# A change to a kernel

A Trainium2 kernel in raw Bass. Each change is traced through the code before it is run; then its result is given, and at the end why.

## The inputs

From the reference program:

~~~python
D_MODEL = 1024
BATCH = 1
SEQ = 512
DEPTH = 2
RMS_EPS = 1e-6
LN_EPS = 1e-5
MIX_WIDTH = D_MODEL
POOL_WIDTH = MIX_WIDTH // 2
POOL_WINDOWS = (2, 4, 8, 16)
POOL_GROUPS = len(POOL_WINDOWS)
POOL_GROUP_DIM = POOL_WIDTH // POOL_GROUPS
SSM_WIDTH = MIX_WIDTH - POOL_WIDTH
SSM_GROUP_DIM = 16
SSM_GROUPS = SSM_WIDTH // SSM_GROUP_DIM
SSM_STATE = 64
DT_MIN = 0.001
DT_MAX = 0.1
CONV_CHANNELS = D_MODEL
CONV_KERNEL = 31
N_EVEN = (DEPTH + 1) // 2
N_ODD = DEPTH // 2
HEAD_DIM = 64
D_FF = 2816
ROPE_THETA = 10000.0
NORM_EPS = 1e-6
NEG_INF = -1e30
A_HEADS = 4
A_VDIM = 2 * HEAD_DIM
A_OUT = A_HEADS * A_VDIM
A_QBLOCK = 128
A_SIZES = (2 * A_HEADS * HEAD_DIM, 2 * A_HEADS * HEAD_DIM, A_OUT)
A_COLS = sum(A_SIZES)
B_HEADS = 8
B_DIM = B_HEADS * HEAD_DIM
B_W_RANK = 64
B_A_RANK = 64
B_G_RANK = 128
B_GN_EPS = 64e-5
B_SIZES = (B_DIM, B_DIM, B_DIM, B_W_RANK, B_A_RANK, B_G_RANK)
B_COLS = sum(B_SIZES)
AB_COLS = A_COLS + B_COLS
C_HEADS = 8
C_KV_GROUPS = 2
CMP_BLOCK = 32
def setup_inputs(seed=0):
    out = dict(first_inputs(seed))
    for name, value in second_inputs(seed + 1).items():
        if name != "x":
            out[name + "_2"] = value
    return out
def setup_inputs(seed=0):
    import zlib
    import numpy as np
    out = dict(_drawn_inputs(seed))
    spreads = {}
    factors = {'ssm_a_re': 64.0,
     'conv_ln_b': 4.896,
     'ffa_norm_2': 4.165,
     'ffb_norm_2': 5.979,
     'diff_subln_2': 21.805,
     'rwkv_a0_2': 3.754,
     'rwkv_kk_2': 5.02,
     'rwkv_ka_2': 2.889,
     'rwkv_lnw_2': 33.538,
     'rwkv_lnb_2': 34.207,
     'nsa_pe_k_2': 64.0,
     'nsa_pe_v_2': 34.576,
     'mlstm_conv_b_2': 64.0,
     'mlstm_ig_b_2': 64.0,
     'mlstm_norm_2': 64.0,
     'final_norm_2': 7.474,
     'ssm_b_re': 2.973,
     'ssm_b_im': 2.998,
     'ssm_c_re': 2.967,
     'ssm_c_im': 2.964,
     'cd_w_in_2': 4.65,
     'cd_w_out_2': 3.624,
     'nsa_w1_k_2': 8.0,
     'nsa_w2_k_2': 8.0,
     'nsa_w1_v_2': 5.131,
     'nsa_w2_v_2': 3.847,
     'mlstm_conv_w_2': 8.0,
     'mlstm_fg_b_2': 8.0}
    for name, (base, spread) in spreads.items():
        noise = np.random.default_rng([zlib.crc32(name.encode()), seed]).standard_normal(out[name].shape)
        drawn = base * np.exp(spread * noise) if base else spread * noise
        out[name] = jnp.asarray(drawn.astype(out[name].dtype))
    for name, factor in factors.items():
        out[name] = (out[name] * factor).astype(out[name].dtype)
    return out
~~~

## The kernel

This version passes the check below. Parts that the changes do not touch are left out, as marked.

~~~python
from contextlib import ExitStack
import math
import numpy as np
import concourse.bass as bass
from concourse import mybir
F32 = mybir.dt.float32
FR = mybir.dt.float32r
I32 = mybir.dt.int32
ACT = mybir.ActivationFunctionType
ALU = mybir.AluOpType
AX = mybir.AxisListType.X
MUL, ADD, SUB, MAX, MIN = ALU.mult, ALU.add, ALU.subtract, ALU.max, ALU.min
P = 128
T = 512
NT = T // P
# ... lines 16 to 44 left out
class Count:
    def __init__(self, sem):
        self.sem, self.n, self.value = sem, 0, {}
    def up(self, *names, by=1):
        self.n += by
        for name in names:
            self.value[name] = self.n
        return self.sem, by
    def also(self, *names):
        for name in names:
            self.value[name] = self.n
# ... lines 56 to 66 left out
    def wait_ge(self, sem, value):
        if value > self.met.get(sem.name, 0):
            self.met[sem.name] = value
            self.e.wait_ge(sem, value)
class Done:
    def then_inc(self, sem, by):
        return self
class Counting:
    def wait_ge(self, sem, value):
        return None
# ... lines 77 to 82 left out
    def activation(self, out, in_, func, bias=0.0, scale=1.0, accum_out=None):
        return Done()
    def tensor_tensor(self, out, a, b, op):
        return Done()
    def tensor_scalar(self, out, a, s0, s1, op0, op1=None):
        return Done()
    def scalar_tensor_tensor(self, out, in0, scalar, in1, op0, op1):
        return Done()
    def tensor_copy(self, out, a):
        return Done()
    def memset(self, out, value):
        return Done()
# ... lines 95 to 100 left out
class Pair:
    def __init__(self, hi, lo):
        self.hf, self.h = hi
        self.lf, self.l = lo
    def part(self, f):
        return Pair((f(self.hf), f(self.h)), (f(self.lf), f(self.l)))
    def cols(self, a, n):
        return self.part(lambda z: z[:, a:a + n])
class Kernel:
    def __init__(self, nc, io, ctx):
        self.nc, self.io = nc, io
        def sem(name):
            return ctx.enter_context(nc.semaphore(name))
# ... lines 114 to 121 left out
        self.total = 53215 - NCOL - NCONST - 160
        mem = self.mem = ctx.enter_context(nc.sbuf_tensor("mem", [P, self.total], F32))
# ... lines 124 to 133 left out
        at = 12288
# ... lines 135 to 141 left out
        self.sq, self.ss, self.rstd = self.nb[0:2], self.nb[2], self.nb[3]
# ... lines 143 to 145 left out
        self.area = at + 16
        self.weights, self.first = weight_order(io)
        self.even, self.odd, self.hidden, self.ab, self.cd = Even(self), Odd(self), Hidden(self), Ab(self), Cd(self)
        self.restart(Guess)
    def restart(self, kind):
        old = self.counts if kind is Count else None
        self.counts = {}
        for name, s in [*zip("PVAG", self.sems), *self.dma_sems.items()]:
# ... lines 154 to 156 left out
        self.P, self.V, self.A, self.G = (self.counts[n] for n in "PVAG")
        if kind is Guess:
            self.bank = {}
        self.held, self.cycle, self.at = {}, list(range(8)), 0
# ... lines 161 to 167 left out
    def pairs(self, a, b, k, n=T):
        return [Pair(self.split(a + i * n, n), self.split(b + i * n, n)) for i in range(k)]
    def pc(self, name, i=0, n=1):
        return self.prm[:, COL[name] + i:COL[name] + i + n]
    def cc(self, name, i=0, n=None):
        n = dict(CONSTS)[name] if n is None else n
        return self.cst[:, CC[name] + i:CC[name] + i + n]
    def acc(self, *name):
        return self.ps[:, self.bank.get(name if len(name) > 1 else name[0], 0), :]
# ... lines 177 to 179 left out
    def take(self, w, name, emptied_by, bank=None):
        if bank is None:
            bank = self.cycle[self.at % len(self.cycle)]
            self.at += 1
        if bank in self.held:
            count, last = self.held[bank]
            w.wait_ge(*count[last])
        self.held[bank] = (emptied_by, name)
        self.bank[name] = bank
        return self.ps[:, bank, :]
# ... lines 190 to 193 left out
class Area:
    def __init__(self, K, top=0):
        self.K, self.top = K, top
    def flat(self, n):
        a = self.K.area + self.top
        self.top += n
        assert a + n <= self.K.total, (a + n, self.K.total)
        return self.K.mem[:, a:a + n]
    def tiles(self, k, n=T):
        return self.flat(k * n).rearrange("p (k n) -> p k n", k=k)
    def pairs(self, k, n=T):
        a = self.K.area + self.top
        self.flat(2 * k * n)
        return self.K.pairs(a, a + k * n, k, n)
def weight_order(io):
    out, first = [], {}
# ... lines 210 to 216 left out
    first[0] = len(out)
# ... lines 218 to 221 left out
    first[1] = len(out)
# ... lines 223 to 227 left out
        first[s] = len(out)
# ... lines 229 to 236 left out
    first[4] = len(out)
# ... lines 238 to 244 left out
    first[7] = len(out)
# ... lines 246 to 258 left out
def b(ap, shape, at):
    return ap.unsqueeze(at).to_broadcast(shape)
def mm(e, out, l, r, start, stop):
    return e.matmul(out, l, r, start=start, stop=stop, skip_group_check=True)
def mm3(e, out, l, r, start, stop):
    mm(e, out, l.h, r.h, start, False)
    mm(e, out, l.h, r.l, False, False)
    return mm(e, out, l.l, r.h, False, stop)
# ... lines 267 to 269 left out
def tt(w, out, a, b, op, *names):
    w.wait_ge(*w.own.now)
    w.e.tensor_tensor(out, a, b, op).then_inc(*w.own.up(*names))
def ts(w, out, a, s0, s1, op0, op1, *names):
    w.wait_ge(*w.own.now)
    if op1 is None:
        w.e.tensor_scalar(out, a, s0, None, op0).then_inc(*w.own.up(*names))
    else:
        w.e.tensor_scalar(out, a, s0, s1, op0, op1).then_inc(*w.own.up(*names))
def stt(w, out, a, s, b, op0, op1, *names):
    w.wait_ge(*w.own.now)
    w.e.scalar_tensor_tensor(out=out, in0=a, scalar=s, in1=b, op0=op0, op1=op1).then_inc(*w.own.up(*names))
# ... lines 282 to 287 left out
def memset(w, out, value, *names):
    w.wait_ge(*w.own.now)
    w.e.memset(out, value).then_inc(*w.own.up(*names))
# ... lines 291 to 296 left out
def act(w, out, a, func, *names, bias=0.0, scale=1.0, accum_out=None):
    w.wait_ge(*w.own.now)
    if accum_out is None:
        w.e.activation(out, a, func, bias=bias, scale=scale).then_inc(*w.own.up(*names))
    else:
        w.e.activation(out, a, func, bias=bias, scale=scale, accum_out=accum_out).then_inc(*w.own.up(*names))
def weights_hi(K, w, upto):
    K_A = K.A
    while K.made_hi < min(upto, len(K.weights)):
        c = K.made_hi
        n = K.weights[c][1]
        w.wait_ge(*K.counts[f"raw{c % NR}"][c])
        if c >= NH:
            w.wait_ge(*K.P["w", c - NH])
        w.e.activation(K.wts[c % NH].h[:, 0:n], K.raws[c % NR][:, 0:n], ACT.Copy).then_inc(*K_A.up(("w", c)))
        K.made_hi += 1
def weights_lo(K, w, upto):
    while K.made_lo_v < min(upto, len(K.weights)):
        c = K.made_lo_v
        n, gpsimd = K.weights[c][1:]
        if not gpsimd:
            t = K.wts[c % NH].cols(0, n)
            w.wait_ge(*K.A["w", c])
            w.e.tensor_tensor(t.l, K.raws[c % NR][:, 0:n], t.hf, SUB).then_inc(*K.V.up(("w", c)))
        K.made_lo_v += 1
def weights_lo_gpsimd(K, w, upto):
    while K.made_lo_g < min(upto, len(K.weights)):
        c = K.made_lo_g
        n, gpsimd = K.weights[c][1:]
        if gpsimd:
            t = K.wts[c % NH].cols(0, n)
            w.wait_ge(*K.A["w", c])
            w.e.tensor_tensor(t.l, K.raws[c % NR][:, 0:n], t.hf, SUB).then_inc(*K.G.up(("w", c)))
        K.made_lo_g += 1
def next_weights(K, w):
    c = K.next_weight
# ... lines 333 to 340 stand in the diff
            per = min(8, kt - k0)
            for k in range(k0, k0 + per):
                count, event = ready(k)
                w.wait_ge(*count[event])
                done = mm3(w.e, acc, ap.cols((k - k0) * P, P), xs[k], k == 0, k == kt - 1)
            ends = [(name, o)] if k == kt - 1 else []
            done.then_inc(*K.P.up(("w", c), *ends))
        yield o
def linear_tok(K, w, name, n, xs, ready, emptied_by):
    accs = [K.take(w, (name, t), emptied_by) for t in range(NT)]
    for k0 in range(0, 8, 2):
        c, ap = next_weights(K, w)
        for k in (k0, k0 + 1):
            count, event = ready(k)
            w.wait_ge(*count[event])
            for t in range(NT):
                done = mm3(w.e, accs[t][:, 0:n], xs[k].cols(t * P, P), ap.cols((k - k0) * n, n), k == 0, k == 7)
        ends = [(name, t) for t in range(NT)] if k0 == 6 else []
        done.then_inc(*K.P.up(("w", c), *ends))
def barrier(K, w, stage):
    for count in (K.P, K.V, K.A, K.G):
        w.wait_ge(*count["end", stage])
def square_scalar(K, w, s, k, ss, sq, scale=1.0):
    if k > 2:
        w.wait_ge(*K.G["ss", s, k - 2])
    w.e.activation(sq[k % 2] if k else ss, K.x[:, k, :], ACT.Square, scale=scale).then_inc(*K.A.up(("sq", s, k)))
def square_gpsimd(K, w, s, k, ss, sq):
    if k:
        w.wait_ge(*K.A["sq", s, k])
        w.wait_ge(*K.G.now)
        w.e.tensor_tensor(ss, ss, sq[k % 2], ADD).then_inc(*K.G.up(("ss", s, k)))
def gained_scalar(K, w, s, k, gain):
    w.e.activation(K.h[k].h, K.x[:, k, :], ACT.Copy, scale=gain(k)).then_inc(*K.A.up(("h", s, k)))
def gained_vector(K, w, s, k, gain):
    w.wait_ge(*K.A["h", s, k])
    w.e.scalar_tensor_tensor(out=K.h[k].l, in0=K.x[:, k, :], scalar=gain(k), in1=K.h[k].hf, op0=MUL,
                             op1=SUB).then_inc(*K.V.up(("h", s, k)))
def norm_tensor(K, w, s, ss):
    acc = K.take(w, ("ms", s), K.V)
    w.wait_ge(*K.G["ss", s, 7])
    mm(w.e, acc, K.cc("ones"), ss, True, True).then_inc(*K.P.up(("ms", s)))
def norm_columns_tensor(K, w, s):
    acc = K.take(w, ("msT", s), K.V)
    for t in range(NT):
        done = mm(w.e, acc[:, t:t + 1], K.ss[:, t * P:(t + 1) * P], K.cc("ones", 0, 1), True, True)
    done.then_inc(*K.P.up(("msT", s)))
def rstd_vector(K, w, name, out, acc, scale, eps):
    w.wait_ge(*K.P[name])
    w.wait_ge(*K.V.now)
    w.e.tensor_scalar(out, acc, scale, eps, MUL, ADD).then_inc(*K.V.up(name))
    w.wait_ge(*K.V.now)
    w.e.reciprocal(out, out).then_inc(*K.V.up(("inverse", name)))
def rstd_scalar(K, w, name, out):
    w.wait_ge(*K.V["inverse", name])
    w.e.activation(out, out, ACT.Sqrt).then_inc(*K.A.up(("rstd", name)))
def enter_vector(K, w, s, columns=False):
    weights_lo(K, w, K.first[s] + 3)
    rstd_vector(K, w, ("ms", s), K.rstd, K.acc("ms", s), 1.0 / 1024, 1e-6)
    if columns:
        rstd_vector(K, w, ("msT", s), K.rT, K.acc("msT", s)[:, 0:4], 1.0 / 1024, 1e-6)
    w.wait_ge(*K.A["rstd", ("ms", s)])
def enter_scalar(K, w, s, columns=False):
    weights_hi(K, w, K.first[s] + 3)
    rstd_scalar(K, w, ("ms", s), K.rstd)
    if columns:
        rstd_scalar(K, w, ("msT", s), K.rT)
def final_vector(K, w, s, gain):
    rstd_vector(K, w, ("ms", s), K.rstd, K.acc("ms", s), 1.0 / 1024, 1e-6)
    w.wait_ge(*K.A["rstd", ("ms", s)])
    for k in range(8):
        w.e.scalar_tensor_tensor(out=K.x[:, k, :], in0=K.x[:, k, :], scalar=gain(k), in1=K.rstd, op0=MUL,
                                 op1=MUL).then_inc(*K.V.up(("final", s, k)))
def parts_scalar(K, w, name, srcs, dst, after):
    for k, (a, d) in enumerate(zip(srcs, dst)):
        w.wait_ge(*after(k))
        w.e.activation(d.h, a, ACT.Copy).then_inc(*K.A.up((name, k)))
def parts_vector(K, w, name, srcs, dst):
# ... lines 418 to 425 stand in the diff
        if o < 8:
            weights_lo(K, w, chunks(o) + 3)
            w.wait_ge(*K.P[("x", s), o])
            acc = K.acc(("x", s), o)
            if factor is None:
                w.e.tensor_tensor(K.x[:, o, :], acc, K.x[:, o, :], ADD).then_inc(*K.V.up((("x", s), o)))
            else:
                w.e.scalar_tensor_tensor(out=K.x[:, o, :], in0=acc, scalar=factor, in1=K.x[:, o, :], op0=MUL,
                                         op1=ADD).then_inc(*K.V.up((("x", s), o)))
        if o and gain is not None:
            gained_vector(K, w, nxt, o - 1, gain)
def out_scalar(K, w, s, chunks, nxt, gain):
    for o in range(8):
        weights_hi(K, w, chunks(o) + 3)
# ... lines 440 to 442 left out
        square_scalar(K, w, nxt, o, K.ss, K.sq)
# ... lines 444 to 451 left out
        at = K.area + m.top
# ... lines 453 to 459 left out
        self.y2 = K.pairs(at, at + 8 * T, 8)
        self.C = m.flat(9 * 512).rearrange("p (g d h) -> p g d h", g=NG, d=9)
        at = K.area + m.top
# ... lines 463 to 475 left out
        self.dt, self.mag, self.co, self.si, self.angle, self.turn = self.v[0], self.v[1], self.v[2], self.v[3], \
# ... lines 477 to 491 left out
def even_tensor(K, w):
    E, e = K.even, w.e
# ... lines 494 to 498 left out
    zed = linear(K, w, "even_z", 8, 8, K.h, h_ready, K.V)
# ... lines 500 to 504 left out
        acc = K.take(w, ("InT", n), K.A)
# ... lines 506 to 511 left out
    accs = [K.take(w, ("lags", i), K.A) for i in range(2)]
    for g in range(NG):
        q, a = g % 4, g // 4
        done = mm(e, accs[a // 4][32 * q:32 * q + 32, a % 4 * P:a % 4 * P + P],
                  E.In[:, g, 0:2, :].rearrange("p d h -> p (d h)"),
                  E.C[:, g, 0:8, :].rearrange("p d h -> p (d h)"), True, True)
# ... lines 518 to 531 left out
        acc = K.take(w, ("mixed", o), K.V)
# ... lines 533 to 536 left out
    for _ in linear(K, w, "even_val", 4, 4, E.us2, us_ready, K.V):
        pass
    for _ in linear(K, w, "even_gate", 4, 4, E.us2, us_ready, K.A):
        pass
    out_tensor(K, w, 0, E.y2, 8, lambda k: (K.V, ("even_y2", k)))
def state_in_tensor(K, w, tl):
    E, e = K.even, w.e
# ... lines 544 to 547 left out
    for i in range(8):
        g, cols = 8 * tl + i, slice(64 * i, 64 * i + 64)
        mm(e, straight[:, cols], E.InT[:, g, :], E.u[:, g, :], True, True)
        mm(e, crossed[0:64, cols], E.InT[:, g, 64:128], E.u[:, g, :], True, True)
        done = mm(e, crossed[64:128, cols], E.InT[:, g, 0:64], E.u[:, g, :], True, True)
    done.then_inc(*K.P.up(("arrived", tl), ("exchanged", tl)))
def state_out_tensor(K, w, tl):
    E, e = K.even, w.e
    acc = K.take(w, ("s5", tl), K.A)
# ... lines 557 to 561 left out
        done = mm(e, acc[:, 64 * i + 1:64 * i + 64], E.C[:, g, 1:9, :].rearrange("p d h -> p (d h)"),
                  E.z[:, 64 * g:64 * g + 63], False, True)
# ... lines 564 to 580 left out
    E = K.even
# ... lines 582 to 591 left out
def even_factors(K, w):
    E = K.even
    t0, t1, t2, t4, nr, kr, ki = *E.v[6:9], E.v[10], E.v[11], E.v[4], E.v[5]
    are, aim = K.pc("a_re", 0, 32), K.pc("a_im", 0, 32)
    w.wait_ge(*K.A["turn"])
# ... lines 597 to 616 left out
    E = K.even
# ... lines 618 to 650 left out
    for _ in range(3):
# ... lines 652 to 660 left out
    E = K.even
# ... lines 662 to 682 left out
def even_scan(K, w, tl):
    E = K.even
# ... lines 685 to 690 left out
    for i in range(8):
        g, cols = 8 * tl + i, slice(64 * i, 64 * i + 64)
# ... lines 693 to 697 left out
def even_u_vector(K, w, o):
    E = K.even
    w.wait_ge(*K.P["even_u", o])
    acc, factor = positions(K.acc("even_u", o)), positions(K.rstd)
# ... lines 702 to 704 left out
    E = K.even
# ... lines 706 to 709 left out
    E = K.even
# ... lines 711 to 730 left out
def even_vector(K, w):
    E = K.even
# ... lines 733 to 742 left out
    w.wait_ge(*K.A["rstd", ("ms", 0)])
# ... lines 744 to 788 left out
    E = K.even
    at = slice(16 * half, 16 * half + 16)
# ... lines 791 to 796 left out
    E = K.even
# ... lines 798 to 805 left out
def even_scalar(K, w):
    E, e = K.even, w.e
# ... lines 808 to 816 left out
    e.activation(E.turn, E.angle, ACT.Abs).then_inc(*K.A.up("turn"))
    e.activation(E.si, E.angle, ACT.Sin).then_inc(*K.A.up("sine"))
    w.wait_ge(*K.V["quarter"])
    e.activation(E.co, E.turn, ACT.Sin).then_inc(*K.A.up("cosine"))
# ... lines 821 to 823 left out
    for o in range(8):
        weights_hi(K, w, c + 4 + o + 4)
        if o == 2:
            for n in range(8):
                w.wait_ge(*K.P["InT", n])
                e.activation(E.InT[:, 4 * n:4 * n + 4, :].rearrange("p g n -> p (g n)"), K.acc("InT", n),
                             ACT.Copy).then_inc(*K.A.up(("InT", n)))
# ... lines 831 to 838 left out
        if o == 4:
            for i in range(2):
                w.wait_ge(*K.P["lags", i])
                e.activation(E.lags[:, 4 * i:4 * i + 4, :].rearrange("p a n -> p (a n)"), K.acc("lags", i),
                             ACT.Copy).then_inc(*K.A.up(("lags", i)))
# ... lines 844 to 858 left out
    for k in range(4):
        w.wait_ge(*K.landed(f"y_in{k}"))
        w.wait_ge(*K.V["states", 3])
        e.activation(chunked(E.us2[k].h), E.ys[:, k, :, :].rearrange("p i c -> p c i"), ACT.Copy).then_inc(
# ... lines 863 to 873 left out
def s5_out_scalar(K, w, tl):
    E, e = K.even, w.e
    w.wait_ge(*K.P["s5", tl])
    e.activation(E.part(E.s5, tl), K.acc("s5", tl), ACT.Copy).then_inc(*K.A.up(("s5", tl)))
# ... lines 878 to 880 left out
def even_gpsimd(K, w):
    E, e = K.even, w.e
# ... lines 883 to 888 left out
    w.wait_ge(*K.G.now)
# ... lines 890 to 892 left out
        w.wait_ge(*K.V["even_u", tl])
        e.dma_start(K.u_dram[tl].rearrange("p d c -> p (d c)"), E.us[:, tl, :]).then_inc(
            *K.counts[f"u_out{tl}"].up("landed", by=16))
    w.wait_ge(*K.V["skip"])
    for q in range(4):
        e.dma_start(K.lag_dram.rearrange("(a q) h n -> q h a n", q=4)[q][:, :, 128:256],
                    E.lags[32 * q:32 * q + 16, :, :]).then_inc(*K.counts["lags_out"].up("landed", by=16))
    w.wait_ge(*K.landed("lag_zeros"))
    w.wait_ge(*K.landed("lags_out"))
    for d in range(LC):
        e.dma_start(E.toeplitz[16 * d:16 * d + 16, :, :],
                    K.lag_dram.rearrange("g h n -> h g n")[:, :, 16 * (d + 1):16 * (d + 1) + 128]).then_inc(
# ... lines 905 to 929 stand in the diff
    h_ready = lambda k: (K.V, ("h", 1, k))
    K.take(w, "total", K.V, bank=7)
    val = linear(K, w, "odd_val", 8, 8, K.h, h_ready, K.V)
    gate = linear(K, w, "odd_gate", 8, 8, K.h, h_ready, K.V)
    zed = linear(K, w, "odd_z", 8, 8, K.h, h_ready, K.V)
    for o in range(8):
        next(val)
        if o == 0:
            norm_tensor(K, w, 1, K.ss)
# ... lines 939 to 1054 stand in the diff
    w.e.activation(E.z[:, o, :], E.z[:, o, :], ACT.Silu).then_inc(*K.A.up(("odd_z", o)))
def odd_scalar(K, w):
    E, e = K.odd, w.e
# ... lines 1058 to 1071 stand in the diff
    weights_hi(K, w, c + 21)
    odd_z_scalar(K, w, 2)
    weights_hi(K, w, c + 22)
    for k in range(8):
        w.wait_ge(*K.V["centred", k])
        if k > 1:
            w.wait_ge(*K.P["deviation", k - 2])
        e.activation(K.sq[k % 2], E.c[:, k, :], ACT.Square).then_inc(*K.A.up(("deviation", k)))
        if k in (2, 5):
            weights_hi(K, w, c + 23 + (k == 5))
# ... lines 1082 to 1092 stand in the diff
                *K.A.up(("ln", k)))
        if k:
            w.wait_ge(*K.V["odd_y", k - 1])
            e.activation(E.y2[k - 1].h, E.c[:, k - 1, :], ACT.Copy).then_inc(*K.A.up(("odd_y2", k - 1)))
    w.wait_ge(*K.V["gg"])
    for o in range(8):
        weights_hi(K, w, c + 24 + o + 3)
        w.wait_ge(*K.V[("x", 1), o])
        gained_scalar(K, w, 3, o, lambda k: K.gg[:, k:k + 1])
        square_scalar(K, w, 2, o, E.sum, E.prods)
        square_scalar(K, w, 3, o, K.ss, K.sq, scale=K.pc("final_norm", o))
# ... lines 1104 to 1110 stand in the diff
class Hidden:
    def __init__(self, K):
        m = Area(K)
        self.hid = m.pairs(FF)
        self.rstd1 = K.mem[:, K.area + m.top - T:K.area + m.top]
def swiglu_tensor(K, w, s):
    K.ring(0, 1, 2, 3, 4, 5, 6, 7)
    h_ready = lambda k: (K.V, ("h", s, k))
    gate = linear(K, w, ("gate", s), FF, 8, K.h, h_ready, K.V)
    up = linear(K, w, ("up", s), FF, 8, K.h, h_ready, K.V)
    for o in range(FF):
        next(gate)
        if o == 0:
            norm_tensor(K, w, s, K.ss)
            if s == 3:
                norm_tensor(K, w, 2, K.odd.sum)
        next(up)
    out_tensor(K, w, s, K.hidden.hid, FF, lambda k: (K.G, ("hid", s, k)))
def between_vector(K, w):
# ... lines 1130 to 1137 left out
    w.wait_ge(*K.A["rstd", ("ms", 3)])
def swiglu_vector(K, w, s, nxt, gain):
# ... lines 1140 to 1144 left out
    for o in range(FF):
# ... lines 1146 to 1148 left out
        if o > 2:
            w.wait_ge(*K.G["hid", s, o - 3])
        tt(w, t, K.acc(("gate", s), o), K.rstd, MUL, (("gate", s), o))
        weights_lo(K, w, c + 2 * o + 4)
        if s == 3 and 1 <= o <= 8:
            w.wait_ge(*K.A["rstd", ("ms", 2)])
            stt(w, K.x[:, o - 1, :], K.x[:, o - 1, :], K.pc("final_norm", o - 1), K.hidden.rstd1, MUL, MUL)
        w.wait_ge(*K.P[("up", s), o])
        w.wait_ge(*K.G["factor", s, o])
        tt(w, t, K.acc(("up", s), o), t, MUL, (("up", s), o))
    out_vector(K, w, s, lambda o: c + 2 * FF + 3 * o + 2, nxt, gain, 0.5)
def swiglu_scalar(K, w, s, nxt, gain):
# ... lines 1161 to 1164 left out
    for o in range(FF):
# ... lines 1166 to 1171 left out
        w.e.activation(K.hidden.hid[o].h, t, ACT.Copy).then_inc(*K.A.up(("hid", s, o)))
    out_scalar(K, w, s, lambda o: c + 2 * FF + 3 * o + 2, nxt, gain)
def swiglu_gpsimd(K, w, s, nxt):
    w.wait_ge(*K.A["rstd", ("ms", s)])
    for o in range(FF):
        t = K.nb[o % 3]
        w.wait_ge(*K.A["silu", s, o])
        w.e.tensor_tensor(t, t, K.rstd, MUL).then_inc(*K.G.up(("factor", s, o)))
        w.wait_ge(*K.A["hid", s, o])
        w.e.tensor_tensor(K.hidden.hid[o].l, t, K.hidden.hid[o].hf, SUB).then_inc(*K.G.up(("hid", s, o)))
    out_gpsimd(K, w, s, lambda o: K.first[s] + 2 * FF + 3 * o + 2, nxt)
NC = 16
def rope_tensor(K, w, name, o, raw, n):
    acc = K.take(w, (name, "turned", o), K.V)
    w.wait_ge(*K.A[name, o])
    mm(w.e, acc[:, 0:n], K.cc("rot"), raw[:, 0:n], True, True).then_inc(*K.P.up((name, "turned", o)))
def rope_scalar(K, w, name, o, raw, n):
    w.wait_ge(*K.P[name, o])
    w.e.activation(raw[:, 0:n], K.acc(name, o)[:, 0:n], ACT.Copy).then_inc(*K.A.up((name, o)))
# ... lines 1191 to 1201 left out
        at = K.area + m.top
# ... lines 1203 to 1212 left out
        at = K.area + m.top
# ... lines 1214 to 1220 left out
        self.pads = raw.rearrange("p (k n) -> p k n", k=2)[:, :, 0:1]
# ... lines 1222 to 1240 left out
        self.G = H[:, 0:4096].rearrange("p (a c k) -> p a c k", a=4, c=NC)
# ... lines 1242 to 1279 left out
        self.diag = nb[:, 256:512].rearrange("p (c k) -> p c k", c=4)
def v4(a):
    return a.rearrange("p (t s) -> p t s", t=NT)
def ab_low_tensor(K, w, a):
    E, cols = K.ab, slice(a * P, (a + 1) * P)
    w.wait_ge(*K.landed("w2a2"))
    w.wait_ge(*K.A["wa"])
    for name, r in (("decay", slice(0, 64)), ("rate", slice(64, 128))):
        acc = K.take(w, (name, a), K.A)
        mm(w.e, acc, E.w2[r, cols], E.wa[r, :], True, True).then_inc(*K.P.up((name, a)))
def ab_heads_tensor(K, w, name, source, ready):
    acc = K.take(w, ("ms", name), K.V)
    for a in range(4):
        w.wait_ge(*ready(a))
        done = mm(w.e, acc[0:8, :], K.cc("heads", 8 * a, 8), source(a), a == 0, a == 3)
    done.then_inc(*K.P.up(("ms", name)))
def ab_spread_tensor(K, w, name, a, factors):
    acc = K.take(w, (name, a), K.V)
    w.wait_ge(*K.A["rstd", ("ms", name)])
    mm(w.e, acc, K.cc("rows", P * a, P)[0:8, :], factors[0:8, :], True, True).then_inc(*K.P.up((name, a)))
def ab_bonus_tensor(K, w, a):
    acc = K.take(w, ("bonus", a), K.V)
    w.wait_ge(*K.V["rk", a])
    mm(w.e, v4(acc), K.cc("bones"), K.ab.be(a), True, True).then_inc(*K.P.up(("bonus", a)))
def ab_lower_tensor(K, w, a):
    E = K.ab
    w.wait_ge(*K.V["prepared", a])
    accs = [K.take(w, ("L", a, par), K.V, bank=6 + par) for par in range(2)]
# ... lines 1308 to 1312 left out
def ab_attention_tensor(K, w):
    E, e = K.ab, w.e
    w.wait_ge(*K.A["av", 3])
    w.wait_ge(*K.V["k", "rope", 3])
    for i in range(20):
# ... lines 1318 to 1326 left out
        if 2 <= i < 18:
# ... lines 1328 to 1330 left out
            w.wait_ge(*K.A["diag", u])
# ... lines 1332 to 1347 left out
def ab_subln_tensor(K, w, hd):
# ... lines 1349 to 1351 left out
    mm(w.e, K.acc("ms", "subln")[0:4, :], K.cc("quarters", 4 * hd, 4), K.ab.sqa[:, hd, :], hd == 0, hd == 3).then_inc(
        *K.P.up(*([("ms", "subln")] if hd == 3 else [])))
def ab_tensor(K, w):
    E, e = K.ab, w.e
# ... lines 1356 to 1358 left out
    for n, _ in enumerate(linear(K, w, "rwkv", 14, 8, K.h, h_ready, K.V)):
# ... lines 1360 to 1375 left out
    for first, name in ((0, "q"), (4, "k")):
        for o, _ in enumerate(linear(K, w, name, 4, 8, K.h, h_ready, K.A)):
# ... lines 1378 to 1391 left out
    for i in range(18):
# ... lines 1393 to 1396 left out
        if i == 1:
            w.wait_ge(*K.A["rstd", ("ms", "subln")])
# ... lines 1399 to 1430 left out
    for a in range(4):
        acc = K.take(w, ("mean", a), K.V)
        w.wait_ge(*K.V["yb", a])
        mm(e, acc, K.cc("bones"), E.vf[:, a, :], True, True).then_inc(*K.P.up(("mean", a)))
    for _ in range(3):
# ... lines 1436 to 1442 left out
        acc = K.take(w, ("gate", a), K.V)
# ... lines 1444 to 1447 left out
def rwkv_b_tensor(K, w, i):
    E, e = K.ab, w.e
    a, t, z = i // 4, i % 4, E.units[i % 3]
    acc = K.take(w, ("turn", i), K.A, bank=0)
# ... lines 1452 to 1455 left out
    tr(K, e, acc[:, 384:512], z.hat[:, 128:256]).then_inc(*K.P.up(("turn", i)))
    accs = [K.take(w, ("ml", i, par), K.V, bank=1 + par) for par in range(2)]
# ... lines 1458 to 1462 left out
        done = mm(e, accs[par][:, 256:384], E.BK[r, a, t, 0, :], E.AR[r, a, t, 1, :], True, True)
    done.then_inc(*K.P.up(("ml", i)))
def rwkv_c_tensor(K, w, i):
    z = K.ab.units[i % 3]
    acc = K.take(w, ("rh", i), K.A, bank=3)
    w.wait_ge(*K.V["ml", i, 1])
    w.wait_ge(*K.A["turn", i])
    for par in range(2):
        done = mm(w.e, acc[:, 64 * par:64 * par + 64], z.ml[:, par, 0:128], z.VT[:, 64 * par:64 * par + 64], True,
                  True)
    done.then_inc(*K.P.up(("rh", i)))
def rwkv_d_tensor(K, w, i):
    z = K.ab.units[i % 3]
    acc = K.take(w, ("uw", i), K.A, bank=3)
    w.wait_ge(*K.V["te", i])
    for par in range(2):
        te, cols = z.te[:, par, :, :].rearrange("p c t -> p (c t)"), slice(64 * par, 64 * par + 64)
        at = P + P * par
        mm(w.e, acc[:, at:at + 64], te, z.rh[:, cols], True, True)
        done = mm(w.e, acc[:, at + 64:at + P], te, z.al[:, cols], True, True)
    done.then_inc(*K.P.up(("uw", i)))
def rwkv_e_tensor(K, w, i):
# ... lines 1485 to 1492 left out
        done = mm(e, accG[r, 0:256].rearrange("p (c k) -> p c k", c=4), wt, z.BX[:, :, r], True, True)
    done.then_inc(*K.P.up(("G", i)))
# ... lines 1495 to 1499 left out
        done = mm(e, accR[r, 128:256], u, ml[:, 256:384], False, True)
# ... lines 1501 to 1508 left out
    E = K.ab
# ... lines 1510 to 1520 left out
    E = K.ab
# ... lines 1522 to 1531 left out
    E = K.ab
# ... lines 1533 to 1541 left out
    E = K.ab
# ... lines 1543 to 1566 left out
    E = K.ab
# ... lines 1568 to 1586 left out
def ab_project_vector(K, w, n):
    E = K.ab
    if n < 14:
        weights_lo(K, w, K.first[4] + n + 3)
        w.wait_ge(*K.P["rwkv", n])
        if n < 2:
            w.wait_ge(*K.G["pads_ab"])
# ... lines 1594 to 1600 left out
def ab_vector(K, w):
    E = K.ab
    c = K.first[4]
    enter_vector(K, w, 4, columns=True)
# ... lines 1605 to 1658 left out
    for i in range(18):
# ... lines 1660 to 1663 left out
        if i == 1:
            for hd in range(4):
                w.wait_ge(*K.P["spread", hd])
# ... lines 1667 to 1683 left out
    for a in range(4):
        w.wait_ge(*K.P["mean", a])
# ... lines 1686 to 1711 left out
    E = K.ab
# ... lines 1713 to 1715 left out
    E = K.ab
# ... lines 1717 to 1720 left out
    E = K.ab
# ... lines 1722 to 1735 left out
def rwkv_e_vector(K, w, i):
    E = K.ab
    a, t, z = i // 4, i % 4, E.units[i % 3]
    w.wait_ge(*K.P["G", i])
    w.wait_ge(*K.G["diag", i])
# ... lines 1741 to 1744 left out
def ab_attention_scalar(K, w):
    E, e = K.ab, w.e
    for i in range(20):
# ... lines 1748 to 1755 left out
        if 1 <= i < 17:
# ... lines 1757 to 1759 left out
            e.activation(E.dg[(i - 1) % 3], K.cc("ident"), ACT.Copy, scale=E.st[(i - 1) % 4][:, 4:5]).then_inc(
                *K.A.up(("diag", i - 1)))
        if 2 <= i < 18:
# ... lines 1763 to 1767 left out
            e.activation(E.pt[u % 2][:, 0:n], K.acc("pt", u)[:, 0:n], ACT.Copy).then_inc(*K.A.up(("pt", u)))
# ... lines 1769 to 1774 left out
    E = K.ab
# ... lines 1776 to 1787 left out
    E, e = K.ab, w.e
    sg, s2, s3 = E.sets[a % 2]
    w.wait_ge(*K.V["sums", a])
    e.activation(s3, s3, ACT.Exp, scale=-DECAY).then_inc(*K.A.up())
    e.activation(sg, s2, ACT.Exp, scale=DECAY).then_inc(*K.A.up())
    w.wait_ge(*K.A.now)
    e.activation(s2, s2, ACT.Exp, scale=-DECAY).then_inc(*K.A.up(("decays", a)))
# ... lines 1795 to 1805 left out
    E, e = K.ab, w.e
    c = K.first[4]
    enter_scalar(K, w, 4, columns=True)
# ... lines 1809 to 1915 left out
    E, e = K.ab, w.e
# ... lines 1917 to 1946 left out
        at = K.area
# ... lines 1948 to 1953 left out
        self.pads = raw[:, :, 0:3]
        self.rope = [(raw[:, i, 0:T], K.nb[i]) for i in range(2)]
        m.flat(16 * T)
        self.y2 = K.pairs(at, at + 8 * T, 8)
        self.sq = [K.mem[:, at + T * k:at + T * k + T] for k in range(4, 8)]
# ... lines 1959 to 1966 left out
        self.sp, self.lf, self.Fr = (rows[32:36, k, :] for k in (1, 2, 3))
# ... lines 1968 to 1981 left out
        self.pc = [H[:, 6144 + 256 * i:6400 + 256 * i].rearrange("p (u n) -> p u n", u=8) for i in range(2)]
# ... lines 1983 to 1993 left out
    E, e = K.cd, w.e
    K.ring(0, 1, 2, 3, 4, 5)
    h_ready = lambda k: (K.V, ("h", 7, k))
    for _ in linear(K, w, "gates", 1, 8, K.h, h_ready, K.V):
# ... lines 1998 to 2013 left out
    for _ in linear(K, w, "blocks", 4, 8, K.h, h_ready, K.V):
# ... lines 2015 to 2034 left out
    E = K.cd
# ... lines 2036 to 2046 left out
    E, e = K.cd, w.e
# ... lines 2048 to 2050 left out
        acc = K.take(w, "vcm", K.A, bank=6)
# ... lines 2052 to 2057 left out
        acc = K.take(w, ("kcm", 0), K.A, bank=6)
# ... lines 2059 to 2067 left out
    E, e = K.cd, w.e
# ... lines 2069 to 2071 left out
        acc = K.take(w, ("Grow", hd), K.A)
# ... lines 2073 to 2100 left out
    acc = K.take(w, "n2", K.V, bank=7)
    for hd in range(4):
        w.wait_ge(*K.A["sq", hd])
        done = mm(w.e, acc[0:4, :], K.cc("quarters", 4 * hd, 4), K.cd.sq[hd], hd == 0, hd == 3)
    done.then_inc(*K.P.up("n2"))
def mlstm_factors_tensor(K, w, p):
    turn = 7 + 3 * p
# ... lines 2108 to 2110 left out
        acc = K.take(w, ("F", hd), K.V, bank=2 * (turn % 2) + c)
        done = mm(w.e, acc, K.cst[0:4, CC["sel"] + P * hd:CC["sel"] + P * hd + P], K.cd.gr[0:4, :], True, True)
# ... lines 2113 to 2350 left out
def nsa_out_vector(K, w, q):
    y2 = K.cd.y2[4 + q]
# ... lines 2353 to 2764 left out
~~~

## The check

Each version is built for the chip and then run in the instruction-level simulator with its race detector on. The run must end, and the outputs must be finite and agree with the reference within bounds. A version can fail by a data race, a semaphore race, a deadlock, NaN or inf, wrong values, a read of memory that it has not written, or a refusal by the build. The simulator fills memory that was never written with NaN and refuses most reads of bytes that still belong to an earlier tile. The race detector takes semaphore waits and drains, with what follows from them, as order. Queue order serves between TensorE's matmuls and transposes, except in the row-tile case below; on another engine it does not order a compute instruction's write after an earlier compute instruction's read, whatever the distance. It also counts as data races, when nothing orders them, two engines on one PSUM bank and 32-partition quadrant, reads included; two matmuls from different row tiles of one tiling mode into one bank and quadrant; and two Pool instructions in which different Q7 cores both read or both write the same 16 partitions, the cores being counted from each operand's start partition. A wait on an engine's compute instruction covers its earlier compute instructions. Most reads of SBUF or PSUM bytes last written under another tensor's name are refused, padding included.

## Change 1, to the kernel above

~~~diff
--- before.py
+++ after.py
@@ -333,8 +333,8 @@
     K.next_weight += 1
     w.wait_ge(*K.lo_count(c)["w", c])
     return c, K.wts[c % NH].cols(0, K.weights[c][1])
-def linear(K, w, name, n_out, kt, xs, ready, emptied_by):
-    for o in range(n_out):
+def linear(K, w, name, n_out, kt, xs, ready, emptied_by, first=0):
+    for o in range(first, n_out):
         acc = K.take(w, (name, o), emptied_by)
         for k0 in range(0, kt, 8):
             c, ap = next_weights(K, w)
@@ -418,8 +418,17 @@
     for k, (a, d) in enumerate(zip(srcs, dst)):
         w.wait_ge(*K.A[name, k])
         w.e.tensor_tensor(d.l, a, d.hf, SUB).then_inc(*K.V.up((name, k)))
-def out_tensor(K, w, s, xs, kt, ready):
-    for _ in linear(K, w, ("x", s), 8, kt, xs, ready, K.V):
+def out_tensor(K, w, s, xs, kt, ready, together=1):
+    if together > 1:
+        accs = [K.take(w, (("x", s), o), K.V) for o in range(together)]
+        chunks = [next_weights(K, w) for _ in range(together)]
+        for k in range(8):
+            count, event = ready(k)
+            w.wait_ge(*count[event])
+            for acc, (c, ap) in zip(accs, chunks):
+                done = mm3(w.e, acc, ap.cols(k * P, P), xs[k], k == 0, k == 7)
+        done.then_inc(*K.P.up(*[("w", c) for c, _ in chunks], *[(("x", s), o) for o in range(together)]))
+    for _ in linear(K, w, ("x", s), 8, kt, xs, ready, K.V, together if together > 1 else 0):
         pass
 def out_vector(K, w, s, chunks, nxt, gain, factor=None):
     for o in range(9):
@@ -905,25 +914,34 @@
             *K.counts["lags_in"].up("landed", by=16))
     out_gpsimd(K, w, 0, lambda o: c + 24 + o, 1)
 PADW = T + 30
-NV = 21
-ND = 31 - NV
+HALF = 10
+NDIAG = 32
+def on_vector(o):
+    return 2 * HALF if o < 7 else HALF
 class Odd:
     def __init__(self, K):
         m = Area(K)
-        g = m.flat(2 * PADW).rearrange("p (k n) -> p k n", k=2)
-        self.g = [g[:, 0, :], g[:, 1, :]]
-        self.pads = g[:, :, 0:30]
         self.c = m.tiles(8)
         self.z = m.tiles(8)
+        g = m.flat(3 * PADW).rearrange("p (k n) -> p k n", k=3)
+        self.g = [g[:, i, :] for i in range(3)]
+        self.pads = g[:, :, 0:30]
+        at = K.area + m.top
+        m.flat(4 * PADW)
+        self.gp = K.pairs(at, at + 2 * PADW, 2, PADW)
+        self.part_pads = K.mem[:, at:at + 4 * PADW].rearrange("p (k n) -> p k n", k=4)[:, :, 0:30]
         self.vb = [m.tiles(2), m.tiles(2)]
-        self.sum = m.flat(T)
-        self.prods = [m.flat(T) for _ in range(2)]
-        self.mean, self.factor = self.vb[0][:, 0, :], self.vb[0][:, 1, :]
+        self.taps = m.pairs(1, 248)[0]
+        self.sum, self.prods = self.c[:, 0, :], [self.c[:, 1, :], self.c[:, 2, :]]
+        self.mean, self.spread = self.vb[0][:, 0, :], self.vb[0][:, 1, :]
+        self.root = m.flat(4)
         at = K.area + m.top
         self.y2 = m.pairs(8)
-        self.diags = [K.mem[:, at + P * i:at + P * i + P] for i in range(3 * ND)]
+        self.diags = K.pairs(at, at + NDIAG * P, NDIAG, P)
+    def turn(self, o, k):
+        return (31 - 2 * HALF) * o + k - on_vector(o)
     def diag(self, o, k):
-        return self.diags[o % 3 * ND + k - NV]
+        return self.diags[self.turn(o, k) % NDIAG]
 def odd_tensor(K, w):
     E, e = K.odd, w.e
     K.ring(0, 1, 2, 3, 4, 5, 6)
@@ -939,116 +957,148 @@
         next(gate)
         if o:
             taps_tensor(K, w, o - 1)
-        if o > 1:
-            total_tensor(K, w, o - 2)
+        if o > 2:
+            total_tensor(K, w, o - 3)
+    taps_tensor(K, w, 7)
+    total_tensor(K, w, 5)
     next(zed)
     next(zed)
-    taps_tensor(K, w, 7)
     total_tensor(K, w, 6)
-    next(zed)
     total_tensor(K, w, 7)
-    for _ in range(3):
+    for _ in range(4):
         next(zed)
     var = K.take(w, ("ms", "ln"), K.V)
     for k in range(8):
         w.wait_ge(*K.A["deviation", k])
-        mm(e, var, K.cc("ones"), K.sq[k % 2], k == 0, k == 7).then_inc(
-            *K.P.up(("deviation", k), *([("ms", "ln")] if k == 7 else [])))
-    for _ in zed:
-        pass
-    out_tensor(K, w, 1, E.y2, 8, lambda k: (K.V, ("odd_y2", k)))
+        for t in range(NT):
+            done = mm(e, var[:, t:t + 1], K.sq[k % 2][:, t * P:(t + 1) * P], K.cc("ones", 0, 1), k == 0, k == 7)
+        done.then_inc(*K.P.up(("deviation", k), *([("ms", "ln")] if k == 7 else [])))
+    next(zed)
+    acc = K.take(w, "spread", K.V)
+    w.wait_ge(*K.V["spread"])
+    mm(e, acc, K.cc("ones"), E.spread, True, True).then_inc(*K.P.up("spread"))
+    next(zed)
+    out_tensor(K, w, 1, E.y2, 8, lambda k: (K.V, ("odd_y2", k)), 3)
 def taps_tensor(K, w, o):
     E = K.odd
     acc = K.take(w, ("taps", o), K.V)
     w.wait_ge(*K.A["diags", o])
-    w.wait_ge(*K.V["g", o])
-    for k in range(NV, 31):
-        done = mm(w.e, acc, E.diag(o, k), E.g[o % 2][:, k:k + T], k == NV, k == 30)
+    w.wait_ge(*K.V["g_low", o])
+    n = on_vector(o)
+    for k in range(n, 31):
+        done = mm3(w.e, acc, E.diag(o, k), E.gp[o % 2].cols(k, T), k == n, k == 30)
     done.then_inc(*K.P.up(("taps", o)))
 def total_tensor(K, w, o):
     w.wait_ge(*K.V["conv", o])
     mm(w.e, K.acc("total"), K.cc("ones"), K.odd.c[:, o, :], o == 0, o == 7).then_inc(
         *K.P.up(*(["total"] if o == 7 else [])))
-def conv_vector(K, w, o, first, last):
-    E = K.odd
-    g, c = E.g[o % 2], E.c[:, o, :]
+def tap_vector(K, w, o, k):
+    E, e = K.odd, w.e
+    g, c = E.g[o % 3], E.c[:, o, :]
+    if k == 0:
+        e.tensor_scalar(c, g[:, 0:T], K.pc("conv_w", 31 * o), K.pc("conv_b", o), MUL, ADD).then_inc(
+            *K.V.up(("tap", o, 0)))
+    else:
+        w.wait_ge(*K.V["tap", o, k - 1])
+        e.scalar_tensor_tensor(out=c, in0=g[:, k:k + T], scalar=K.pc("conv_w", 31 * o + k), in1=c, op0=MUL,
+                               op1=ADD).then_inc(*K.V.up(("tap", o, k)))
+def taps_vector(K, w, o, first, last):
     for k in range(first, last):
-        if k == 0:
-            ts(w, c, g[:, 0:T], K.pc("conv_w", 31 * o), K.pc("conv_b", o), MUL, ADD)
-        else:
-            stt(w, c, g[:, k:k + T], K.pc("conv_w", 31 * o + k), c, MUL, ADD)
-    if last == NV:
-        w.wait_ge(*K.P["taps", o])
-        tt(w, c, K.acc("taps", o), c, ADD, ("conv", o), ("taps", o))
+        if 0 <= o < 8:
+            tap_vector(K, w, o, k)
+        if 1 <= o:
+            tap_vector(K, w, o - 1, HALF + k)
+def conv_vector(K, w, o):
+    c = K.odd.c[:, o, :]
+    w.wait_ge(*K.P["taps", o])
+    w.wait_ge(*K.V["tap", o, on_vector(o) - 1])
+    w.e.tensor_tensor(c, K.acc("taps", o), c, ADD).then_inc(*K.V.up(("conv", o), ("taps", o)))
+def scaled_vector(K, w, name, o, out):
+    w.wait_ge(*K.P[name, o])
+    w.e.tensor_tensor(out, K.acc(name, o), K.rstd, MUL).then_inc(*K.V.up((name, o)))
 def odd_z_vector(K, w, o):
-    w.wait_ge(*K.P["odd_z", o])
-    tt(w, K.odd.z[:, o, :], K.acc("odd_z", o), K.rstd, MUL, ("odd_z", o))
+    scaled_vector(K, w, "odd_z", o, K.odd.z[:, o, :])
 def odd_vector(K, w):
-    E = K.odd
+    E, e = K.odd, w.e
     c = K.first[1]
     enter_vector(K, w, 1)
+    w.wait_ge(*K.A["taps_high"])
+    e.tensor_tensor(E.taps.l, K.pc("conv_w", 0, 248), E.taps.hf, SUB).then_inc(*K.V.up("taps_low"))
     for o in range(8):
         weights_lo(K, w, c + 2 * o + 3)
-        w.wait_ge(*K.P["odd_val", o])
-        tt(w, E.vb[o % 2][:, 0, :], K.acc("odd_val", o), K.rstd, MUL, ("odd_val", o))
-        if o:
-            conv_vector(K, w, o - 1, 0, 6)
+        scaled_vector(K, w, "odd_val", o, E.vb[o % 2][:, 0, :])
+        taps_vector(K, w, o - 1, 0, 3)
         weights_lo(K, w, c + 2 * o + 4)
-        w.wait_ge(*K.P["odd_gate", o])
-        tt(w, E.vb[o % 2][:, 1, :], K.acc("odd_gate", o), K.rstd, MUL, ("odd_gate", o))
-        if o:
-            conv_vector(K, w, o - 1, 6, 9)
-        if o > 1:
-            w.wait_ge(*K.P["taps", o - 2])
+        scaled_vector(K, w, "odd_gate", o, E.vb[o % 2][:, 1, :])
+        taps_vector(K, w, o - 1, 3, 5)
         if o == 0:
             w.wait_ge(*K.G["pads"])
         w.wait_ge(*K.A["odd_gate", o])
-        tt(w, E.g[o % 2][:, 30:PADW], E.vb[o % 2][:, 0, :], E.vb[o % 2][:, 1, :], MUL, ("g", o))
-        if o:
-            conv_vector(K, w, o - 1, 9, NV)
-    conv_vector(K, w, 7, 0, 2)
+        g = E.g[o % 3][:, 30:PADW]
+        e.tensor_tensor(g, E.vb[o % 2][:, 0, :], E.vb[o % 2][:, 1, :], MUL).then_inc(*K.V.up(("g", o)))
+        taps_vector(K, w, o - 1, 5, 7)
+        w.wait_ge(*K.A["g_high", o])
+        e.tensor_tensor(E.gp[o % 2].l[:, 30:PADW], g, E.gp[o % 2].hf[:, 30:PADW], SUB).then_inc(
+            *K.V.up(("g_low", o)))
+        taps_vector(K, w, o - 1, 7, HALF)
+        if o > 1:
+            conv_vector(K, w, o - 2)
     weights_lo(K, w, c + 19)
-    conv_vector(K, w, 7, 2, 8)
+    taps_vector(K, w, 7, 0, 4)
     odd_z_vector(K, w, 0)
     weights_lo(K, w, c + 20)
-    conv_vector(K, w, 7, 8, 14)
+    taps_vector(K, w, 7, 4, 8)
     odd_z_vector(K, w, 1)
-    conv_vector(K, w, 7, 14, NV)
+    taps_vector(K, w, 7, 8, HALF)
+    conv_vector(K, w, 6)
+    conv_vector(K, w, 7)
     weights_lo(K, w, c + 21)
     odd_z_vector(K, w, 2)
     weights_lo(K, w, c + 22)
     w.wait_ge(*K.P["total"])
     ts(w, E.mean, K.acc("total"), 1.0 / 1024, None, MUL, None, "total")
+    w.wait_ge(*K.V["total"])
     for k in range(8):
-        tt(w, E.c[:, k, :], E.c[:, k, :], E.mean, SUB, ("centred", k))
+        e.tensor_tensor(E.c[:, k, :], E.c[:, k, :], E.mean, SUB).then_inc(*K.V.up(("centred", k)))
         if k in (2, 5):
             weights_lo(K, w, c + 23 + (k == 5))
     odd_z_vector(K, w, 3)
     odd_z_vector(K, w, 4)
     odd_z_vector(K, w, 5)
     weights_lo(K, w, c + 26)
-    rstd_vector(K, w, ("ms", "ln"), E.factor, K.acc("ms", "ln"), 1.0 / 1024, 1e-5)
+    rstd_vector(K, w, ("ms", "ln"), E.root, K.acc("ms", "ln")[:, 0:4], 1.0 / 1024, 1e-5)
+    w.wait_ge(*K.A["rstd", ("ms", "ln")])
+    tt(w, E.spread.rearrange("p (t n) -> p t n", t=NT), b(K.cc("ident"), [P, NT, P], 1), b(E.root, [P, NT, P], 2), MUL,
+       "spread")
     odd_z_vector(K, w, 6)
-    odd_z_vector(K, w, 7)
-    w.wait_ge(*K.A["rstd", ("ms", "ln")])
+    weights_lo(K, w, c + 27)
+    w.wait_ge(*K.P["spread"])
     for k in range(10):
         if k < 8:
-            tt(w, E.c[:, k, :], E.c[:, k, :], E.factor, MUL, ("ln", k))
+            e.tensor_tensor(E.c[:, k, :], E.c[:, k, :], K.acc("spread"), MUL).then_inc(
+                *K.V.up(("ln", k), *(["spread"] if k == 7 else [])))
+        if k == 1:
+            odd_z_vector(K, w, 7)
         if 1 <= k < 9:
             w.wait_ge(*K.A["ln", k - 1])
-            tt(w, E.c[:, k - 1, :], E.c[:, k - 1, :], E.z[:, k - 1, :], MUL, ("odd_y", k - 1))
+            w.wait_ge(*K.A["odd_z", k - 1])
+            e.tensor_tensor(E.c[:, k - 1, :], E.c[:, k - 1, :], E.z[:, k - 1, :], MUL).then_inc(
+                *K.V.up(("odd_y", k - 1)))
         if k > 1:
             w.wait_ge(*K.A["odd_y2", k - 2])
-            tt(w, E.y2[k - 2].l, E.c[:, k - 2, :], E.y2[k - 2].hf, SUB, ("odd_y2", k - 2))
+            e.tensor_tensor(E.y2[k - 2].l, E.c[:, k - 2, :], E.y2[k - 2].hf, SUB).then_inc(
+                *K.V.up(("odd_y2", k - 2)))
     tt(w, K.gg, K.pc("final_norm", 0, 8), K.pc("ffa_norm", 0, 8), MUL, "gg")
     out_vector(K, w, 1, lambda o: c + 24 + o, 3, lambda k: K.gg[:, k:k + 1])
 def diags_scalar(K, w, o):
     E = K.odd
-    if o > 2:
-        w.wait_ge(*K.P["taps", o - 3])
-    for k in range(NV, 31):
-        w.e.activation(E.diag(o, k), K.cc("ident"), ACT.Copy, scale=K.pc("conv_w", 31 * o + k)).then_inc(*K.A.up())
-    K.A.also(("diags", o))
+    for k in range(on_vector(o), 31):
+        before = E.turn(o, k) - NDIAG
+        if before >= 0:
+            w.wait_ge(*K.P["taps", before // (31 - 2 * HALF)])
+        d, i = E.diag(o, k), 31 * o + k
+        w.e.activation(d.h, K.cc("ident"), ACT.Copy, scale=E.taps.hf[:, i:i + 1]).then_inc(*K.A.up())
+        w.e.activation(d.l, K.cc("ident"), ACT.Copy, scale=E.taps.lf[:, i:i + 1]).then_inc(*K.A.up(("diags", o)))
 def odd_z_scalar(K, w, o):
     E = K.odd
     w.wait_ge(*K.V["odd_z", o])
@@ -1058,14 +1108,19 @@
     c = K.first[1]
     w.wait_ge(*K.V["even_y2", 7])
     e.dma_start(K.cst[:, LATE:NCONST], K.io["consts1"]).then_inc(*K.counts["consts1"].up("landed", by=16))
+    e.activation(E.taps.h, K.pc("conv_w", 0, 248), ACT.Copy).then_inc(*K.A.up("taps_high"))
     enter_scalar(K, w, 1)
     w.wait_ge(*K.P[("x", 0), 7])
+    w.wait_ge(*K.V["taps_low"])
     for o in range(8):
         weights_hi(K, w, c + 2 * o + 3)
         diags_scalar(K, w, o)
         weights_hi(K, w, c + 2 * o + 4)
         w.wait_ge(*K.V["odd_gate", o])
         e.activation(E.vb[o % 2][:, 1, :], E.vb[o % 2][:, 1, :], ACT.Sigmoid).then_inc(*K.A.up(("odd_gate", o)))
+        w.wait_ge(*K.G["pads"])
+        w.wait_ge(*K.V["g", o])
+        e.activation(E.gp[o % 2].h[:, 30:PADW], E.g[o % 3][:, 30:PADW], ACT.Copy).then_inc(*K.A.up(("g_high", o)))
     for o in range(2):
         weights_hi(K, w, c + 19 + o)
         odd_z_scalar(K, w, o)
@@ -1082,11 +1137,12 @@
     for o in range(3, 6):
         odd_z_scalar(K, w, o)
     weights_hi(K, w, c + 26)
-    rstd_scalar(K, w, ("ms", "ln"), E.factor)
+    rstd_scalar(K, w, ("ms", "ln"), E.root)
     odd_z_scalar(K, w, 6)
-    odd_z_scalar(K, w, 7)
-    w.wait_ge(*K.P["taps", 7])
+    weights_hi(K, w, c + 27)
     for k in range(9):
+        if k == 2:
+            odd_z_scalar(K, w, 7)
         if k < 8:
             w.wait_ge(*K.V["ln", k])
             e.activation(E.c[:, k, :], E.c[:, k, :], ACT.Silu, bias=K.pc("ln_b", k), scale=K.pc("ln_g", k)).then_inc(
@@ -1104,7 +1160,8 @@
 def odd_gpsimd(K, w):
     E = K.odd
     w.wait_ge(*K.V["even_y2", 7])
-    memset(w, E.pads, 0.0, "pads")
+    memset(w, E.pads, 0.0)
+    memset(w, E.part_pads, 0.0, "pads")
     for o in range(8):
         square_gpsimd(K, w, 2, o, E.sum, E.prods)
         square_gpsimd(K, w, 3, o, K.ss, K.sq)
~~~

### Trace

1. The hunks in order.
 - `linear` gains `first=0`.
 - `out_tensor` gains `together`: three banks and three chunks opened at once.
 - `Odd` is laid out again: c, z, three g rows, gp pairs (4*PADW), vb, taps, root, and y2 sharing its bytes with 64 diag tiles. sum and prods now lie in c.
 - `odd_tensor`: order of taps, total and z; the variance goes into four columns of one bank; a new "spread" matmul.
 - `taps_tensor`: mm3 on gp.
 - The vector side: tap chains of two channels interleaved, `conv_vector`, `g_low`, root, spread, and ln reading PSUM.
 - `diags_scalar`: ring of 32. `odd_scalar`: taps_high, g_high, later z 7, wait on taps 7 removed.
 - `odd_gpsimd`: memset of part_pads.

2. `linear` with `first=0` behaves as before. In `out_tensor`, o = 0..2 take three banks and chunks c+24..c+26. `linear(..., 3)` then yields o = 3..7, so each chunk is used once. The three groups are in three banks, so their start flags do not meet. One `done` names all events.

3. Space: c 4096, z 4096, g 1626, gp 2168, vb 2048, taps 496, root 4, y2 8192, total 22726 words. The old total was 21052. NCOL, NCONST and the base are not printed, so the limit cannot be formed. diags: 2*32*128 = 8192 words, exactly y2.

4. Do the new pads hit Even's y2 while TensorE still reads it? `odd_gpsimd` waits only on `K.V["even_y2", 7]`, but Pool first runs `out_gpsimd(..., 1)`, whose `square_gpsimd` waits `K.A["sq", s, 7]`. That square reads x[7] of stage 0. Its hidden wait (lines 440 to 442) is not shown; with it, all of stage 0's matmuls precede.

5. Diag ring. turn = 11*o + k - on_vector(o): o=0 gives 0..10, o=2 gives 22..32, o=7 (k 10..30) gives 77..97. For turn 32, before = 0, so there is a wait on taps 0. For o=3, before reaches 11: taps 1. For o=7, before 45..65: taps 4 and 5. No tile is rewritten early, and taps 5 needs nothing from diags 7, so no cycle.

6. gp[o%2] has two slots; who keeps g_high(2) off taps 0? Scalar ran `diags_scalar(2)` just before and waited taps 0. In general the last turn gives taps o-2. `g_low` waits on A g_high, which carries that order to VectorE.

7. g ring of three. g(3) overwrites g(0), last read by tap (0,19) in trip 2. `conv_vector(0)` waits `K.V["tap", o, 19]` at the end of trip 2. Scalar's read of g(0) is covered by `K.A["g_high", 0]`. Tap (o,0) reads g(o) after V waited A g_high o, which itself waited V g o. vb is covered by the same chain.

8. conv: trips 2..7 finish conv 0..5. The tail runs taps 7 0..9 with tap 6 10..19, then conv 6 and 7. TensorE's total 0 at trip 3 needs conv 0 from trip 2; total 5 comes after taps 7, needing g_low 7, which VectorE issues before conv 5. No cycle.

9. Banks on the ring 0..6: val0 0, ms 1, gate0 2, val1 3, gate1 4, taps0 5; later taps6 2, taps7 3, z0 4, z1 5, z2 6, z3 0, z4 1, z5 2, ("ms","ln") 3, z6 4, "spread" 5, z7 6, x0..x2 0..2, x3 3, x4 4, x5 5. Each take waits on an event that V raises earlier, for x5 on V "spread" meant as the last ln.

10. The variance matmuls: for each k, t = 0..3 write `var[:, t:t + 1]` with start = (k == 0). All four are in bank 3 on all quadrants. The Trainium skill's PSUM page says a `first_mm` clears the bits of the whole 2 KiB bank over the written quadrants. After k=0, t=0 column 0's bit is set; t=1 clears it, t=2 and t=3 clear again. After k=0 only column 3 keeps its bit. At k=1, columns 0..2 have clear bits, so they overwrite and lose the term of k=0. Tokens 0..383 get a variance short of 128 of 1024 channels: values about 6 % too large. This is a wrong-value fault if the run gets that far.

11. The event "spread" on VectorE. It is raised by `tt(w, E.spread..., MUL, "spread")` and again by `*K.V.up(("ln", k), *(["spread"] if k == 7 else []))`. `up` does `self.value[name] = self.n`: one key, the later number wins. Say the tt gives count n; then odd_z 6 gives n+1, ln 0 n+3, and ln 7 a number more than ten above.

12. Which number does TensorE use in `w.wait_ge(*K.V["spread"])`? The lookup and the lines 154 to 156 that carry values between passes are left out. `restart(Count)` keeps `old`, so values of a full earlier trace are at hand; and `odd_vector` is traced as one function, so before or after it the key holds ln 7's number. `diags_scalar` raises `("diags", o)` many times and counts on the same last-wins rule. So TensorE waits for ln 7.

13. Follow it. TensorE stands before `mm(e, acc, K.cc("ones"), E.spread, ...)`, whose completion raises P "spread". VectorE before ln 0 does `w.wait_ge(*K.P["spread"])`. ln 7 cannot issue before ln 0, on one in-order queue. TensorE waits for ln 7, VectorE for the TensorE matmul: a closed cycle on every schedule. ScalarE then stops at `K.V["ln", 0]`.

14. Remaining places. y2.h over diags without the wait on taps 7: scalar waits V odd_y, after conv 7, which waited P taps 7. sum in c[0]: written after V x(1,0), which follows all reads of c; its reader in stage 3 precedes up 0, and so the write of hid[0]. Spread's operands are SBUF with step-0 broadcasts; ln takes one PSUM input, legal. part_pads is zeroed before A and V write beside it, through `K.G["pads"]`.

15. Two faults stand: the cycle on "spread", and the cleared bits of the variance columns. The variance error would only show in compared outputs, while the cycle stops the run before any output of this stage. The forecast is a hang; wrong values are the alternative should the unseen lookup resolve the name differently.

Verdict before the run: it deadlocks (chance of passing: 3 in 100).

### Result

The version read memory that it had not written, or went out of bounds.

~~~text
RuntimeError: Attempt to read data for sbuf tensor part34410_542_97 (id: 57) accessed memory that's potentially conflicting with
  - mem (line 123, 
~~~

## Trying a fix

The refused read belongs to `part34410_542_97`, whose width 542 is PADW = 512 + 30, so it is a row of `E.gp`, likely `gp[0]`'s high part. The conflicting owner is `mem`, of line 123; the message is cut there. The new `part_pads` views `K.mem`, so Pool zeroes columns 0..29 under `mem`, while ScalarE and VectorE write 30..541 under the part names. `taps_tensor` then reads `cols(k, T)` from k = 20 (10 for o = 7), which takes in pad columns. All four part rows share this slip. A repair can write the pads through `h` and `l`. Pool subtractions already write `l` in that form, so adding two zeroed `E.pads` rows serves. The trace's two faults, steps 10 and 13, lie behind this one and are mended too.

~~~diff
--- before.py
+++ after.py
@@ -930,5 +930,4 @@
         m.flat(4 * PADW)
         self.gp = K.pairs(at, at + 2 * PADW, 2, PADW)
-        self.part_pads = K.mem[:, at:at + 4 * PADW].rearrange("p (k n) -> p k n", k=4)[:, :, 0:30]
         self.vb = [m.tiles(2), m.tiles(2)]
         self.taps = m.pairs(1, 248)[0]
@@ -972,9 +971,10 @@
         w.wait_ge(*K.A["deviation", k])
         for t in range(NT):
-            done = mm(e, var[:, t:t + 1], K.sq[k % 2][:, t * P:(t + 1) * P], K.cc("ones", 0, 1), k == 0, k == 7)
+            done = mm(e, var[:, t:t + 1], K.sq[k % 2][:, t * P:(t + 1) * P], K.cc("ones", 0, 1), k == 0 and t == 0,
+                      k == 7)
         done.then_inc(*K.P.up(("deviation", k), *([("ms", "ln")] if k == 7 else [])))
     next(zed)
     acc = K.take(w, "spread", K.V)
-    w.wait_ge(*K.V["spread"])
+    w.wait_ge(*K.V["spread_in"])
     mm(e, acc, K.cc("ones"), E.spread, True, True).then_inc(*K.P.up("spread"))
     next(zed)
@@ -1070,5 +1070,5 @@
     w.wait_ge(*K.A["rstd", ("ms", "ln")])
     tt(w, E.spread.rearrange("p (t n) -> p t n", t=NT), b(K.cc("ident"), [P, NT, P], 1), b(E.root, [P, NT, P], 2), MUL,
-       "spread")
+       "spread_in")
     odd_z_vector(K, w, 6)
     weights_lo(K, w, c + 27)
@@ -1162,5 +1162,7 @@
     w.wait_ge(*K.V["even_y2", 7])
     memset(w, E.pads, 0.0)
-    memset(w, E.part_pads, 0.0, "pads")
+    for p in E.gp:
+        tt(w, p.h[:, 0:30], E.pads[:, 0, :], E.pads[:, 1, :], ADD)
+        tt(w, p.l[:, 0:30], E.pads[:, 0, :], E.pads[:, 1, :], ADD, "pads")
     for o in range(8):
         square_gpsimd(K, w, 2, o, E.sum, E.prods)
~~~

Every pad column is now written under its part's name, and the last of four Pool additions raises "pads", which ScalarE awaits before g_high. TensorE waits for the multiply's own count "spread_in", while bank 5 is still released by ln 7. One start flag clears all four variance columns, whose first writes then overwrite. No space is added. The risk left is in the late part of stage 1, which has not run yet, and in left-out lines. Chance of passing: 77 in 100.

The patched version passed the check.

The run confirms that with pads written through `h` and `l` the read is accepted and stage 1 finishes; it was not run on a chip. Those hunks only quiet the check, since the same zeros stand in the same bytes. They cost one memset exchanged for four Pool additions, each behind a wait. `spread_in` and the single start flag are aimed at real faults, but no run tested either alone. That the row is `gp[0]`'s high part remains a guess.

## Why change 1 failed

The check's own rule decides the case: "Most reads of SBUF or PSUM bytes last written under another tensor's name are refused, padding included." Before the change the only padded rows in `Odd` were those of `g`, whose pads were zeroed and read through `K.mem`, so one name covered both.

By the code a chip would read the intended zeros: ScalarE waits for `K.G["pads"]` before `g_high`, and TensorE waits for `g_low` after that. Only the checker objects to this fault.

The trace in hindsight. Step 14 stopped short at "part_pads is zeroed before A and V write beside it, through `K.G["pads"]`". It settled the order and did not ask whether a view of `K.mem` and a pair from `K.pairs` count as one tensor. `K.pairs` builds on `self.split(a + i * n, n)`, from offsets and not from an access pattern of `mem`. With the check's name rule, that should have left the question open. The body of `split` is not printed.

Step 15 ranked only two later faults. The first tap matmul comes long before the "spread" matmul and the variance, so neither could be met first.

The patched version has neither of those two: VectorE's multiply raises `"spread_in"`, for which TensorE waits, and the start flag is `k == 0 and t == 0`. Step 10's mechanism agrees with the Trainium skill's PSUM page. Its size was a little low: losing 128 of 1024 equal terms raises the factor by about 7 %, not 6 %.

To carry over. When a change writes bytes through one tensor's view, padding included, check that every read of them before they are written again uses the same tensor name, as well as that the write is ordered first.
